# A change to a kernel

A Trainium2 kernel in raw Bass. Each change is traced through the code before it is run; then its result is given, and at the end why.

## The inputs

From the reference program:

~~~python
D_MODEL = 2048
BATCH = 1
SEQ = 256
DEPTH = 2
DEC_BATCH = 8
DEC_SEQ = 1
PAST_LEN = 2048
PAGE_SIZE = 128
N_A_LAYERS = DEPTH // 2
N_B_LAYERS = DEPTH - N_A_LAYERS
RMS_EPS = 1e-6
D_POOL = D_MODEL
POOL_WINDOWS = (2, 4, 8, 16)
N_POOL_GROUPS = len(POOL_WINDOWS)
POOL_GROUP_DIM = D_POOL // N_POOL_GROUPS
POOL_STATE = max(POOL_WINDOWS) - 1
HEAD_DIM = 128
DIL_PATTERNS = ((128, 1), (512, 4), (2048, 16))
N_DIL_GROUPS = len(DIL_PATTERNS)
HEADS_PER_GROUP = D_MODEL // 256
N_KV_HEADS = HEADS_PER_GROUP // 2
KV_DIM = N_KV_HEADS * HEAD_DIM
DIL_BLOCK = 128
MAX_WINDOW = max(w for w, _ in DIL_PATTERNS)
N_MEM = 256
MEM_HEADS = 4
MEM_HEAD_DIM = 128
MEM_DIM = MEM_HEADS * MEM_HEAD_DIM
D_FF = -(-8 * D_MODEL // (3 * 256)) * 256
kernel_name = 'yoco_pool_dilated_mem_decoder_step'
~~~

The reference program's inputs, by name, type and shape:

~~~text
x_prompt: float32 [1, 256, 2048]
x_sample: float32 [8, 1, 2048]
mem_prompt: float32 [1, 256, 2048]
state_pool: float32 [1, 8, 15, 2048]
cache_win_k: float32 [8, 2048, 4, 128]
cache_win_v: float32 [8, 2048, 4, 128]
cache_mem_k: float32 [2, 8, 256, 4, 128]
cache_mem_v: float32 [2, 8, 256, 4, 128]
norm_mix: float32 [2, 2048]
norm_mem_q: float32 [2, 2048]
norm_mem_kv: float32 [2, 2048]
norm_ffn: float32 [2, 2048]
pool_w_in: float32 [1, 2048, 2048]
pool_w_group: float32 [1, 4, 512, 512]
pool_scale: float32 [1, 2048]
pool_w_out: float32 [1, 2048, 2048]
norm_kv: float32 [2048]
w_k_shared: float32 [2048, 512]
w_v_shared: float32 [2048, 512]
dil_w_q: float32 [1, 2048, 3072]
dil_w_o: float32 [1, 1024, 2048]
mem_w_q: float32 [2, 2048, 512]
mem_w_k: float32 [2, 2048, 512]
mem_w_v: float32 [2, 2048, 512]
mem_w_o: float32 [2, 512, 2048]
ffn_w_gate: float32 [2, 2048, 5632]
ffn_w_up: float32 [2, 2048, 5632]
ffn_w_down: float32 [2, 5632, 2048]
norm_final: float32 [2048]
~~~

## The kernel

This version passes the check below. Parts that the changes do not touch are left out, as marked.

~~~python
from contextlib import ExitStack
import numpy as np
import concourse.bass as bass
from concourse import mybir
F32 = mybir.dt.float32
F32R = mybir.dt.float32r
ALU = mybir.AluOpType
ACT = mybir.ActivationFunctionType
AX = mybir.AxisListType
P = 128
D = 2048
DC = D // P
TP = 256
TS = 8
T = TP + TS
# ... lines 16 to 20 left out
NG = 3
# ... lines 22 to 25 left out
NST = 15
# ... lines 27 to 29 left out
BLK = 2048
NSPLIT = 4
PARTS = (16, 16, 12)
GAIN = {"memkv": (0, 16), "mix": (32, 48), "memq": (64, 80), "ffn": (96, 112), "kv": (128,), "final": (144,),
# ... lines 34 to 46 left out
N0, G0 = {}, {}
# ... lines 48 to 59 left out
for _l in range(2):
    CACHED += [((f"mk{_l}", i), s) for i, s in enumerate((9, 10, 5, 9))]
    CACHED += [((f"mv{_l}", i), s) for i, s in enumerate((0, 1, 2, 3))]
# ... lines 63 to 72 left out
KT0 = {"m0": 0, "m1": TS}
STORED = [64, 64, 128, 128, 192, 192]
GAINS_IN = 16 * 7
XHI = {"memkv0": 0, "mix0": 1}
XS0 = {"memq0": 0, "ffn0": 16, "kv": 32, "mix1": 48, "memq1": 64, "ffn1": 80}
# ... lines 78 to 84 stand in the diff
    with ctx:
        def sb(name, shape, dt=F32):
            return ctx.enter_context(nc.sbuf_tensor(name, shape, dt))
        def sem(name):
            return ctx.enter_context(nc.semaphore(name))
# ... lines 90 to 94 left out
        raw = sb("raw", [P, NSPLIT, BLK])
        kx = sb("kx", [P, 2 * BLK])
        x = sb("x", [P, DC, T])
        with nc.sbuf_tensor("xs", [P, DC, 2, T], F32R) as xs:
            pass
        xs_flat = sb("xs_flat", [P, DC * 2 * T])
        with nc.sbuf_tensor("hA", [P, 8, 2, T], F32R) as hA:
# ... lines 102 to 105 left out
        att = sb("att", [P, 16 * T])
# ... lines 107 to 112 left out
        ident = sb("ident", [P, P])
        ones = sb("ones", [P, P])
        gains = sb("gains", [P, 176])
        R = sb("R", [P, T])
        Rc = sb("Rc", [P, 3])
        ssq = sb("ssq", [P, 2, T])
        eps = sb("eps", [P, 1])
        small = sb("small", [P, 32])
        ssqc = sb("ssqc", [P, 6])
        memT = kx[:, :].rearrange("p (m t) -> p m t", m=DC)
        tmp = sb("tmp", [P, 2360])
        qd = att[:, 0:12 * T].rearrange("p (a g h t) -> p a g h t", a=2, g=NG, h=2)
        qm = att[:, 0:4 * T].rearrange("p (h t) -> p h t", h=NH_MEM)
        NJ = P + 1
        def sample_keys():
            return kx[:, 0:TS * NG * NJ].rearrange("p (g b j) -> p g b j", g=NG, b=TS)
        def sample_values_at(kv, g, b):
            if kv == KVH - 1:
                home, at = xs_flat, 1152 + g * 1024
            elif g == 0:
                home, at = (kx, TS * NG * NJ) if b < TS - 1 else (tmp, 2064 - (TS - 1) * P)
            else:
                home, at = ((mKT[:, 0].rearrange("p h t -> p (h t)"), mV[:, 0].rearrange("p c k -> p (c k)"))[g - 1], 0)
            return home, at + b * P
        rows_in, rows_turned = kx[:, 0:NG * MEMD], kx[:, NG * MEMD:2 * NG * MEMD]
        k_turned = nc.dram_tensor("k_turned", (NG * MEMD, TS * P), F32, kind="Internal").ap()
        def KTm(b):
            home, at = ((kx, 0), (att, 4 * T), (kx, BLK), (hA_flat, 8 * T))[b // 2]
            return home[:, at + (b % 2) * 1024:at + (b % 2 + 1) * 1024].rearrange("p (h j) -> p h j", h=NH_MEM)
        QzD = att[:, 3168:3552].rearrange("p (k g b c) -> p k g b c", k=KVH, g=NG, b=TS)
        QzM = att[:, 3936:4064].rearrange("p (b h c) -> p b h c", b=TS, h=NH_MEM)
# ... lines 144 to 146 left out
        UP = TP + 16
        U, Ta, Tb = (tmp[:, i * 2 * UP:(i + 1) * 2 * UP].rearrange("p (m t) -> p m t", m=2) for i in range(3))
        wsum = tmp[:, 6 * UP:6 * UP + 128].rearrange("p (m b) -> p m b", m=DC)
        ut = kv_flat[:, 1024:1536].rearrange("p (m t) -> p m t", m=DC)
        ut_rows = kv_flat[:, 1536:2048]
# ... lines 152 to 157 stand in the diff
        zF = xs_flat[:, 0:16 * T].rearrange("p (j m t) -> p j m t", j=8, m=2)
        gain_rows = att[:, 2048:2304]
        VT = att[:, 2048:2048 + 4 * T].rearrange("p (h t) -> p h t", h=KVH)
        S = tmp[:, 0:1152]
        def scores_of(h):
# ... lines 163 to 167 left out
        PsDf = att[:, 3552:3552 + NG * NJ]
        PsD = PsDf.rearrange("p (g j) -> p g j", g=NG)
        PTzD = att[:, 3940:4036].rearrange("p (g b c) -> p g b c", g=NG, b=TS)
        OsD = att[:, 4036:4164]
# ... lines 172 to 174 left out
        stdc = sb("stdc", [P, 3])
        sq = sb("sq", [P, 2, T])
        Vsm = sq[0:TS, :, :].rearrange("p m t -> p (m t)")[:, 0:MEMD]
        sq_flat = sq[:, :, :].rearrange("p m t -> p (m t)")
        Vrep = sq_flat[:, 0:MEMD]
        scales = tmp[:, 2064:2320].rearrange("p (i q) -> p i q", i=2)
        PsM = sq[:, :, 0:TP]
        acc = ctx.enter_context(nc.psum_tensor("acc", [P, 4, 512], F32))
        ab = ctx.enter_context(nc.psum_tensor("ab", [P, 4, 512], F32))
# ... lines 184 to 187 left out
        turned = sem("turned")
# ... lines 189 to 193 left out
        stat_ready, std_ready = sem("stat_ready"), sem("std_ready")
# ... lines 195 to 197 left out
        sq_ready, sq_added = sem("sq_ready"), sem("sq_added")
# ... lines 199 to 206 left out
        kt_ready, kt_free = sem("kt_ready"), sem("kt_free")
        qz_ready = sem("qz_ready")
        v_used = sem("v_used")
        cached_in = [sem(f"cached_in{i}") for i in range(15)]
# ... lines 211 to 216 stand in the diff
        stored = [sem("stored0"), sem("stored1")]
        out_done = sem("out_done")
        side_turned, side_free = sem("side_turned"), sem("side_free")
        vs_done = sem("vs_done")
# ... lines 221 to 272 left out
        def raw_as(slot, nk):
            return raw[:, slot, :].rearrange("p (k c) -> p k c", k=nk)
        def cached(key, j=0):
# ... lines 276 to 286 left out
            if key[0][0] == "m":
                home, at = {5: (hA_flat, 8 * T), 9: (kv_flat, 0), 10: (kx, BLK)}.get(s, (xs_flat, s * BLK))
                return home[:, at:at + BLK]
            raise KeyError(key)
        def load_cached(eng, key):
# ... lines 292 to 295 left out
            elif key == ("x", 0):
                eng.dma_start(cached(key), a["x_prompt"][0, 0:P, :]).then_inc(done, 16)
            elif key == ("x", 1):
                eng.dma_start(cached(key), a["x_prompt"][0, P:2 * P, :]).then_inc(done, 16)
            elif kind == "x":
                eng.dma_start(cached(key), a["x_sample"][:, 0, :].rearrange("b (h c) -> (b h) c", h=2)).then_inc(done, 16)
            elif kind == "state":
                rows = a["state_pool"][0].rearrange("b t c -> (b t) c")
                for j in range(2):
                    eng.dma_start(cached(key, j)[0:TS * NST, :], rows[:, 1024 * j:1024 * (j + 1)]).then_inc(done, 16)
            elif kind[0] == "m":
# ... lines 307 to 311 left out
        def landed(eng, n, half, more=0):
            eng.wait_ge(raw_in[n % NSPLIT][half], more * 4 + 16 * (n // NSPLIT + 1))
        def half_block(buf, n, half):
            return buf[:, n % NSPLIT, half * BLK // 2:(half + 1) * BLK // 2]
        def by_columns(n):
            name = [p for p, nb, _ in PHASES if nb and N0[p] <= n][-1]
            return name in ("grp", "mo0", "mo1", "f0d2", "f1d2", "doa", "dob")
# ... lines 319 to 326 stand in the diff
            return rows, dst[:, 1024 * j:1024 * (j + 1)], src, Rc[0:rows, c:c + 1]
        block = ctx.enter_context(nc.Block())
        @block.sync
        def _(eng):
            def load_block(n):
# ... lines 332 to 355 left out
            def cols(w, k0, nk, c):
# ... lines 357 to 366 left out
            while n < NBLOCKS:
                name = [p for p, nb, _ in PHASES if nb and N0[p] <= n][-1]
                if name in in_loop and n == N0[name]:
# ... lines 370 to 372 left out
                    if name[2] == "g":
                        loop_blocks(name, turns, per, lambda i, j: cols(
                            a["ffn_w_gate" if j < 2 else "ffn_w_up"][l], 8 * (j % 2), 8, i * 256 + f0 * P))
                    else:
                        loop_blocks(name, turns, per, lambda i, j: cols(
# ... lines 378 to 381 left out
                n += 1
                if n == NSPLIT:
                    load_cached(eng, ("x", 0))
                if n == NSPLIT + 2:
                    load_cached(eng, ("x", 2))
# ... lines 387 to 399 stand in the diff
            following = counter()
            def hi_half(n, half, more=0):
                landed(eng, n, half, more)
                nc.scalar.activation(half_block(whi, n, half), half_block(raw, n, half), ACT.Copy).then_inc(hi_ready, 1)
            def hi(n, more=0):
                for half in range(2):
                    hi_half(n, half, more)
            def upto(n):
                while at[0] <= min(n, NBLOCKS - 1):
                    hi(at[0])
                    at[0] += 1
            def root(k, width=T, cols=0):
                eng.wait_ge(stat_ready, k)
                if width:
                    last = nc.scalar.activation(std[:, 0:width], ab[:, 3, 0:width], ACT.Sqrt, bias=eps[:, :], scale=1.0 / D)
# ... lines 415 to 421 stand in the diff
                following(eng, nb_ready)
                for out, in_, b, d in parts:
                    last = nc.scalar.activation(out, in_, ACT.Exp, bias=small[:, b:b + 1], scale=SCALE,
                                                accum_out=small[:, d:d + 1])
                last.then_inc(e_ready, 1)
            def side_copy(k, out):
                eng.wait_ge(side_turned, k + 1)
                rows, width = out.shape
                nc.scalar.copy(out, ab[0:rows, 0:2, :].rearrange("p b c -> p (b c)")[:, 0:width]).then_inc(side_free, 1)
# ... lines 431 to 435 left out
            def squares(gen, j, g):
                q = SQ0[gen]
                eng.wait_ge(acc_free, g + 1)
                if j > 1 or j and q:
                    eng.wait_ge(sq_added, 8 * q + j - 1)
                nc.scalar.activation((sq if j else ssq)[:, :, :], x[:, 2 * j:2 * j + 2, :], ACT.Square).then_inc(sq_ready, 1)
# ... lines 442 to 456 left out
            def memory_keys_turned(l, b):
                eng.wait_ge(kt_ready, KT0[f"m{l}"] + b + 1)
                src = ab[:, 0:2, :] if b < 4 else acc[:, 2 * (G0[f"mq{l}"] % 2):2 * (G0[f"mq{l}"] % 2) + 2, :]
# ... lines 460 to 469 left out
            def mem_attention(l):
# ... lines 471 to 476 left out
                def samples_exp(q):
                    softmax_exp([(PsM[:, q, :], acc[:, sc + q, 0:TP], 16 + q, 20 + q)])
# ... lines 479 to 532 left out
            eng.dma_start(ident[:, :], a["c_ident"]).then_inc(ident_in, 16)
# ... lines 534 to 538 left out
            eng.wait_ge(turned, TURN0["memload0"] + 2)
# ... lines 540 to 566 left out
            nc.scalar.activation(stdc[:, 0:2], ssqc[:, 0:2], ACT.Sqrt, bias=eps[:, :], scale=1.0 / D).then_inc(std_ready, 1)
# ... lines 568 to 588 left out
            for gi in range(4):
                upto(N0["grp"] + gi + 2)
                for j in range(2):
# ... lines 592 to 594 left out
                    for m in range(2):
                        c = GAIN["scale"][0] + 4 * gi + 2 * j + m
                        last = nc.scalar.activation(zF[:, 2 * gi + j, m, :], acc[:, 2 * (g % 2) + m, 0:T], ACT.Copy, scale=gains[:, c:c + 1])
# ... lines 598 to 613 left out
            for m in range(0, DC, 2):
# ... lines 615 to 621 left out
            def dil_exp(h):
                c = 2 * (h == NH - 1)
                softmax_exp([(part, part, c + i, 4 + c + i) for i, part in enumerate(scores_of(h))])
# ... lines 625 to 634 left out
            def last_scales(h):
                eng.wait_ge(inverse_ready, h - 5)
                for i in range(2):
                    d = 12 + 2 * (h == NH - 1) + i
                    last = nc.scalar.activation(scales[:, i, :], ident[:, :], ACT.Copy, scale=small[:, d:d + 1])
# ... lines 640 to 666 left out
            high_items("ffn1", 1)
            ffn(1)
            for j in range(8):
                upto(N0["f1d2"] + 3 * (j // 2) + 4)
                squares("final", j, G0["f1d2"] + j)
# ... lines 672 to 678 stand in the diff
                rows, dst, src, r = output_item(k)
                nc.scalar.activation(dst, src, ACT.Copy, scale=r).then_inc(y_out[1], 1)
        @block.tensor
        def _(eng):
            mm = nc.tensor.matmul
# ... lines 684 to 689 left out
            def products(out, s, col, tile, first, last):
                hi_, lo_ = tile
                w_hi, w_lo = whi[:, s, col:col + P], wlo[:, s, col:col + P]
                mm(out, w_hi, hi_, start=first, stop=False)
                mm(out, w_hi, lo_, start=False, stop=False)
                return mm(out, w_lo, hi_, start=False, stop=last)
# ... lines 696 to 704 left out
            def pair_item(n, g, nb, tile, ready=None, nmore=0, gmore=0, width=T, after_first=None, halves=None):
                item_free(g, gmore)
                for i in range(nb):
                    for k in range(8):
                        if k % 4 == 0:
                            block_ready(n + i, k // 4, nmore)
                        if ready is not None:
                            ready(8 * i + k)
                        for m in range(2):
                            last = products(acc[:, 2 * (g % 2) + m, 0:width], (n + i) % NSPLIT, k * 256 + m * P,
# ... lines 715 to 721 left out
            def pair_phase(name, items, nb, tile, ready=None, width=T, after_first=None):
                for j in range(items):
                    pair_item(N0[name] + nb * j, G0[name] + j, nb, tile, ready if j == 0 else None, width=width,
                              after_first=after_first if j == 0 else None)
            def pair_loop(name, turns, items, tile, ready=None):
                with eng.Fori(0, turns) as i:
                    for j in range(items):
                        pair_item(N0[name] + 2 * j, G0[name] + j, 2, tile, ready if j == 0 else None,
                                  nmore=2 * items * i, gmore=items * i)
            def quad_item(n, g, nb, tile, ready, after_first=None):
                for i in range(nb):
                    block_ready(n + i, 1)
                    for m in range(4):
                        if i == 0 and m % 2 == 0:
                            item_free(g + m // 2)
                        for k in range(4):
                            if m == 0 and ready is not None:
                                ready(4 * i + k)
                            last = products(acc[:, 2 * ((g + m // 2) % 2) + m % 2, 0:T], (n + i) % NSPLIT,
# ... lines 741 to 743 left out
            def value_phase(name, tile, ready, after=None, after_block=0):
                n, g = N0[name], G0[name]
                item_free(g)
                for i in range(4):
                    s = (n + i) % NSPLIT
                    for k in range(4):
                        if k % 2 == 0:
                            eng.wait_ge(hi_ready, 2 * (n + i) + k // 2 + 1)
                        if ready is not None:
                            ready(4 * i + k)
                        w_hi = whi[:, s, k * 512:(k + 1) * 512]
                        for c in range(2):
                            x_hi, x_lo = (part[:, c * P:(c + 1) * P] for part in (tile or xtile)(4 * i + k))
                            mm(acc[:, 2 * (g % 2) + c, :], x_hi, w_hi, start=i == k == 0, stop=False)
                            mm(acc[:, 2 * (g % 2) + c, :], x_lo, w_hi, start=False, stop=False)
                    for k in range(4):
# ... lines 760 to 762 left out
                        for c in range(2):
                            x_hi = (tile or xtile)(4 * i + k)[0][:, c * P:(c + 1) * P]
                            last = mm(acc[:, 2 * (g % 2) + c, :], x_hi, w_lo, start=False, stop=i == 3 and k == 3)
# ... lines 766 to 769 left out
            def side_turn(k, parts):
                if k:
                    eng.wait_ge(side_free, k)
                for rows, j, n, src in parts:
                    last = nc.tensor.transpose(ab[0:rows, j // 4, (j % 4) * P:(j % 4) * P + n],
                                               src, ident[0:src.shape[0], 0:src.shape[0]])
                last.then_inc(side_turned, 1)
            def turn_item(g, parts):
                item_free(g)
                for rows, j, n, src in parts:
                    last = nc.tensor.transpose(acc[0:rows, 2 * (g % 2) + j // 4, (j % 4) * P:(j % 4) * P + n],
                                               src, ident[0:src.shape[0], 0:src.shape[0]])
                last.then_inc(turned, 1)
            def row_statistics(k, d, samples):
                eng.wait_ge(diag_ready, d)
                for c in range(2):
                    last = mm(ab[:, 3, c * P:(c + 1) * P], ones[:, :], sq_flat[:, c * P:(c + 1) * P], start=True, stop=True)
                if samples:
                    last = mm(ab[:, 3, TP:T], ones[:, :], ssq[:, 0, 0:TS], start=True, stop=True)
                last.then_inc(stat_ready, 1)
            def statistics(gen):
                q = SQ0[gen]
# ... lines 792 to 803 stand in the diff
                sc, vo = 2 * (g % 2), 2 * ((g + 1) % 2)
                def scores(h):
                    eng.wait_ge(acc_free, g + h // 2 + 1)
                    if h == 0:
                        eng.wait_ge(kt_free, k0 + 4)
                    if h >= 2:
                        eng.wait_ge(e_ready, E0[f"m{l}"] + h - 1)
                    for q in range(2):
                        last = mm(ab[:, h % 2, q * TP:(q + 1) * TP], qm[:, h, q * P:(q + 1) * P], mKT[:, l, h, :],
                                  start=True, stop=True)
                    last.then_inc(s_ready, 1)
                def turn_probabilities(h):
                    following(eng, p_ready)
                    for k in range(2):
                        for q in range(2):
                            last = nc.tensor.transpose(ab[:, 2, k * TP + q * P:k * TP + (q + 1) * P],
                                                       Pm[:, h % 2, q, k * P:(k + 1) * P], ident[:, :])
                    last.then_inc(t_ready, 1)
                def weigh(h):
# ... lines 823 to 825 left out
                    out = acc[:, vo + 1, 0:TP] if h % 2 else ab[:, 3, 0:TP]
                    for k in range(2):
                        last = mm(out, mV[:, l, k, h * P:(h + 1) * P], PTm[:, k, :], start=k == 0, stop=k == 1)
                    last.then_inc(o_ready, 1)
                def turn_keys(b):
# ... lines 831 to 834 left out
                    elif b:
                        eng.wait_ge(kt_free, k0 + b)
                    rows = cached(key).rearrange("p (b k c) -> p b k c", b=2, k=2)
                    for h in range(NH_MEM):
                        for k in range(2):
                            j = 2 * h + k
                            dst = (ab[:, j // 4] if b < 4 else acc[:, sc + j // 4])[:, (j % 4) * P:(j % 4 + 1) * P]
                            last = nc.tensor.transpose(dst, rows[:, b % 2, k, h * P:(h + 1) * P], ident[:, :])
                    last.then_inc(kt_ready, 1)
                def sample_scores(q):
                    eng.wait_ge(qz_ready, l + 1)
                    eng.wait_ge(kt_free, k0 + TS)
                    for h in range(NH_MEM):
                        for b in range(4 * q, 4 * q + 4):
                            r = 32 * (b % 4)
                            last = mm(acc[r:r + NH_MEM, sc + q, 0:TP], QzM[:, b, h, :], KTm(b)[:, h, :],
# ... lines 851 to 853 left out
                def turn_samples(q):
                    following(eng, p_ready)
                    for k in range(2):
                        last = nc.tensor.transpose(ab[:, q, k * P:(k + 1) * P], PsM[:, q, k * P:(k + 1) * P], ident[:, :])
                    last.then_inc(t_ready, 1)
                def sample_values(q, between=None):
# ... lines 860 to 862 left out
                    for k in range(2):
                        for h in range(NH_MEM):
                            for b in range(4 * q, 4 * q + 4):
                                rows = cached((f"mv{l}", b // 2)).rearrange("p (b k c) -> p b k c", b=2, k=2)
                                r = 32 * (b % 4)
                                last = mm(acc[r:r + NH_MEM, vo + q, 0:P], PTzM[:, k, b, h, :],
                                          rows[:, b % 2, k, h * P:(h + 1) * P], start=k == h == 0, stop=k == 1 and h == NH_MEM - 1)
# ... lines 870 to 873 left out
                def turn_outputs(q):
                    following(eng, os_ready)
                    nc.tensor.transpose(ab[:, q, TP:TP + P], Os[:, q, :], ident[:, :]).then_inc(t_ready, 1)
# ... lines 877 to 927 left out
            def dil_out(h):
# ... lines 929 to 931 left out
                mm(ab[:, head_bank(h), P:TP], V[:, 1, v], PT[:, TP:TP + P], start=False, stop=True).then_inc(o_ready, 1)
# ... lines 933 to 950 left out
            def dil_sample_values(kv):
                following(eng, pt_ready)
                eng.wait_ge(*((values_landed, 64 * (kv + 1)) if kv < KVH - 1 else (last_values, 48)))
                for g in range(NG):
                    for q in range(2):
                        for i in range(4):
                            b = 4 * q + i
                            home, at = sample_values_at(kv, g, b)
# ... lines 959 to 961 left out
            def dil_turn_outputs(kv):
                following(eng, os_ready)
                nc.tensor.transpose(ab[:, sample_bank(kv), P:2 * P], OsD, ident[:, :]).then_inc(t_ready, 1)
# ... lines 965 to 975 left out
            def last_head_out(h):
# ... lines 977 to 979 left out
                mm(ab[:, head_bank(h), P:TP], V[:, 1, v], PT[:, TP:TP + P], start=False, stop=True).then_inc(last_out, 1)
# ... lines 981 to 988 left out
            def second_products(i, k0, k1):
# ... lines 990 to 993 left out
                for m in range(2 * (i % 2), 2 * (i % 2) + 2):
                    for k in range(k0, k1):
                        last = products(acc[:, 2 * (g % 2) + m % 2, 0:T], n % NSPLIT, k * 512 + m * P, htile(4 + k), k == 0, k == 3)
# ... lines 997 to 1026 left out
            for i in range(12):
                mm(acc[:, 3, 0:P], ones[:, :], ones[:, :], start=True, stop=True)
# ... lines 1029 to 1033 left out
            def keep_busy(n):
                for _ in range(n):
                    mm(ab[:, 3, 0:P], ones[:, :], ones[:, :], start=True, stop=True)
# ... lines 1037 to 1040 left out
            nc.tensor.transpose(ab[:, 0, 0:P], gain_rows[:, 0:P], ident[:, :])
            nc.tensor.transpose(ab[:, 0, P:P + 48], gain_rows[0:48, P:2 * P], ident[0:48, 0:48]).then_inc(gains_turned, 1)
            cached_landed(eng, ("mem", 1))
            item_free(G0["memload1"])
            for m in range(8):
                last = nc.tensor.transpose(acc[:, m // 4, (m % 4) * P:(m % 4 + 1) * P],
                                           cached(("mem", 1))[:, m * P:(m + 1) * P], ident[:, :])
                if m % 4 == 3:
                    last.then_inc((first_turned, turned)[m // 4], 1)
# ... lines 1050 to 1078 left out
            def turn_output(k):
                c, j = divmod(k, 2)
                g = G0["y"] + k
                eng.wait_ge(y_ready, 4 * j + 4)
                if k < 2:
# ... lines 1084 to 1096 stand in the diff
                    g_, d_ = f"f{l}g{part}", f"f{l}d{part}"
                    turns = PARTS[part] // 2
                    if part == 0:
                        pair_item(N0[g_], G0[g_], 2, xtile, xs_wait(f"ffn{l}"), after_first=lambda: statistics(f"ffn{l}"))
                        pair_item(N0[g_] + 2, G0[g_] + 1, 2, xtile)
# ... lines 1102 to 1109 left out
                    else:
                        for q in range(4):
                            if l == 1 and q == 3:
                                turn_output(2)
# ... lines 1114 to 1122 left out
            def turn_shared(k, of, g):
                eng.wait_ge(acc_free, g + 2)
                side_turn(SIDE[k], [(P, 4 * c + h, P, of[:, h, c * P:(c + 1) * P]) for c in range(2) for h in range(KVH)])
            def turn_shared_samples(k, of):
                side_turn(SIDE[k] + 1, [(TS, h, P, of[:, h, TP:T]) for h in range(KVH)])
# ... lines 1128 to 1145 left out
            dil_last()
            pair_phase("doc", 4, 1, htile)
            mem_layer(1)
            eng.wait_ge(y_ready, 4)
            turn_output(0)
# ... lines 1151 to 1159 stand in the diff
            at = [0]
            following = counter()
            def lo(n, more=0):
                for half in range(2):
                    eng.wait_ge(hi_ready, more * 2 + (2 * n + half + 1))
                    v.tensor_tensor(half_block(wlo, n, half), half_block(raw, n, half), half_block(whi, n, half).bitcast(F32),
                                    ALU.subtract).then_inc(lo_ready, 1)
            def upto(n):
                while at[0] <= min(n, NBLOCKS - 1):
                    lo(at[0])
                    at[0] += 1
            def block_used(n, more=0, half=2):
                eng.wait_ge(half_used, more * 2 + (2 * n + half))
            def banks(g, width=T):
                return acc[:, 2 * (g % 2):2 * (g % 2) + 2, 0:width]
            def columns(g):
                return acc[:, 2 * (g % 2):2 * (g % 2) + 2, :].rearrange("p b (s c) -> p (b s) c", c=P)
            def twice(ap):
                return ap.rearrange("p (o t) -> p o t", o=1).to_broadcast([P, 2, ap.shape[1]])
            def rms(k, width=T, cols=0, signal=None):
                eng.wait_ge(std_ready, k + 1)
                if width:
                    v.reciprocal(R[:, 0:width], std[:, 0:width])
# ... lines 1183 to 1189 stand in the diff
            def split_x(gain, m0, width=T):
                def dst(m, part):
                    return xs[:, m, part, 0:width]
                for m in (m0, m0 + 1):
                    v.tensor_scalar(dst(m, 0), x[:, m, 0:width], gains[:, gain + m:gain + m + 1], None, ALU.mult)
                eng.drain()
                for m in (m0, m0 + 1):
                    v.scalar_tensor_tensor(out=dst(m, 1), in0=x[:, m, 0:width], scalar=gains[:, gain + m:gain + m + 1],
                                           in1=dst(m, 0).bitcast(F32), op0=ALU.mult, op1=ALU.subtract).then_inc(xs_ready, 1)
# ... lines 1199 to 1204 left out
            def add_x(g, m0):
                dst = x[:, m0:m0 + 2, :]
                v.tensor_tensor(dst, banks(g), dst, ALU.add).then_inc(acc_free, 1)
            def final_tiles(m0):
                eng.drain()
                for m in (m0, m0 + 1):
                    c = GAIN["final"][0] + m
                    last = v.tensor_scalar(xg[:, m, :], x[:, m, :], gains[:, c:c + 1], None, ALU.mult)
                last.then_inc(y_ready, 1)
            def split_h(h, t, src, tn=2):
# ... lines 1215 to 1219 left out
            v.memset(ones[:, :], 1.0).then_inc(ones_ready, 1)
            v.memset(eps[:, :], EPS)
            v.memset(ab[:, :, :], 0.0).then_inc(zeros_ready, 1)
            def memory_turned(g, c, j):
                eng.wait_ge(turned, g + 1)
# ... lines 1225 to 1228 left out
            v.tensor_copy(memT[:, 0:4, P:2 * P], acc[:, 0, :].rearrange("p (s c) -> p s c", c=P)).then_inc(first_copied, 1)
            eng.wait_ge(turned, G0["memload1"] + 1)
            v.tensor_copy(memT[:, 4:8, P:2 * P], acc[:, 1, :].rearrange("p (s c) -> p s c", c=P)).then_inc(acc_free, 1)
# ... lines 1232 to 1242 left out
            def diagonals(c0):
# ... lines 1244 to 1249 left out
                for c in range(2):
                    last = v.tensor_scalar(sq_flat[:, c * P:(c + 1) * P], ident[:, :], ssqc[:, c0 + c:c0 + c + 1], None, ALU.mult)
# ... lines 1252 to 1256 left out
            def memory_values(l):
                g = G0[f"memv{l}"]
                block_used(N0[f"memv{l}"] + 3)
                for c in range(2):
                    last = v.tensor_scalar(mV[:, l, c, :], acc[:, 2 * (g % 2) + c, :], Rc[:, c:c + 1], None, ALU.mult)
# ... lines 1262 to 1273 left out
            def state_turned(j):
                eng.wait_ge(side_turned, SIDE["st"] + j + 1)
                for q in range(2):
                    w = 2 << (2 * j + q)
                    rows = side_columns[:, 4 * q:4 * q + 4, 0:TS * NST].rearrange("p s (b t) -> p s b t", t=NST)
# ... lines 1279 to 1307 left out
            eng.wait_ge(stat_ready, STAT["mem"])
# ... lines 1309 to 1312 left out
            v.tensor_reduce(ssq[:, 0, 0:TS], squares.rearrange("p m b -> p b m"), AX.X, ALU.add).then_inc(diag_ready, 1)
# ... lines 1314 to 1337 left out
            for j in range(8):
# ... lines 1339 to 1356 left out
                for i in range(gi + 1):
                    dst, first = (Ta, Tb)[i % 2], 2 * step - 1
# ... lines 1359 to 1405 left out
            def samples_out(bank, heads, q):
                src = bank.rearrange("p (m r) -> p r m", r=32)[:, 0:heads, :]
                dst = [hA[:, 0:heads, part, TP + 4 * q:TP + 4 * q + 4] for part in range(2)]
# ... lines 1409 to 1411 left out
            def mem_attention(l):
# ... lines 1413 to 1439 left out
                def samples_turned(q):
                    following(eng, t_ready)
                    cols = ab[:, q, 0:2 * P].rearrange("p (k m r) -> p k m r", k=2, r=32)
                    dst = PTzM.rearrange("p k b h c -> p k b (h c)")
# ... lines 1444 to 1446 left out
                def samples_rows(q):
                    eng.wait_ge(v_used, VU0[f"m{l}"] + 4 * q + 4)
                    v.tensor_copy(Os[:, q, :], acc[:, 2 * ((g + 1) % 2) + q, 0:P]).then_inc(os_ready, 1)
# ... lines 1450 to 1504 left out
            def ffn(l, gen):
                for part in range(3):
# ... lines 1507 to 1538 left out
                    if part < 2:
                        nd, gd = N0[f"f{l}d{part}"], G0[f"f{l}d{part}"]
                        with eng.Fori(0, 4) as i:
                            for j in range(2):
# ... lines 1543 to 1545 left out
                                dst = x[:, bass.ds(4 * i + 2 * j, 2), :]
                                v.tensor_tensor(dst, banks(gd + j), dst, ALU.add).then_inc(acc_free, 1)
# ... lines 1548 to 1635 left out
            def dil_samples_turned(bank=3):
                following(eng, t_ready)
                cols = ab[:, bank, 0:NG * P].rearrange("p (g i r) -> p g i r", g=NG, r=32)
# ... lines 1639 to 1647 left out
            def dil_samples_out(kv, bank=3):
                following(eng, t_ready)
                src = ab[:, bank, P:2 * P].rearrange("p (i q h) -> p q h i", q=16, h=2)[:, 0:2]
                dst = [hA[:, 2 * kv:2 * kv + 2, part, TP:T].rearrange("p h (q i) -> p q h i", q=2) for part in range(2)]
                v.tensor_copy(dst[0], src)
                eng.drain()
                v.tensor_tensor(dst[1], src, dst[0].bitcast(F32), ALU.subtract).then_inc(h_ready, 1)
# ... lines 1655 to 1679 left out
            for hp in range(4):
                for j in range(6):
                    n, g = N0["dq"] + 6 * hp + j, G0["dq"] + 3 * hp + j // 2
                    upto(n + 2)
                    if j % 2:
                        block_used(n)
                        dst = qd[:, hp % 2, j // 2]
                        v.tensor_tensor(dst, banks(g), twice(R[:, :]), ALU.mult).then_inc(acc_free, 1)
                        eng.drain()
                        for q in range(2):
                            v.tensor_copy(QzD[:, hp, j // 2, 4 * q:4 * q + 4, 2 * q:2 * q + 2],
                                          dst[:, :, TP + 4 * q:TP + 4 * q + 4].rearrange("p h b -> p b h"))
                    if j == 5:
                        v.tensor_copy(sample_keys()[:, :, :, P],
                                      KT[:, hp, TP:T].rearrange("p (o b) -> p o b", o=1).to_broadcast([P, NG, TS]))
# ... lines 1695 to 1699 left out
            def last_inverses(h):
                d = 12 + 2 * (h == NH - 1)
                following(eng, e_ready)
                v.reciprocal(small[:, d:d + 2], small[:, d - 8:d - 6]).then_inc(inverse_ready, 1)
# ... lines 1704 to 1738 left out
                if j in (1, 3):
                    upto(N0["doc"] + j // 2 + 1)
                if j > 3:
                    upto(N0["doc"] + min(j - 1, 5))
# ... lines 1743 to 1750 stand in the diff
        @block.gpsimd
        def _(eng):
            gp = nc.gpsimd
            def add_squares(gen):
                q = SQ0[gen]
                for j in range(1, 7 if gen == "final" else 8):
                    eng.wait_ge(sq_ready, 8 * q + j + 1)
                    gp.tensor_tensor(ssq[:, :, :], ssq[:, :, :], sq[:, :, :], ALU.add).then_inc(sq_added, 1)
                    eng.drain()
                if gen != "final":
                    gp.tensor_tensor(ssq[:, 0, :], ssq[:, 0, :], ssq[:, 1, :], ALU.add).then_inc(sq_added, 1)
# ... lines 1762 to 1780 left out
            def quadrant(rows, j, first=0, n=32):
                return rows[32 * j + first:32 * j + first + n, :]
            def store_keys(dst, rows, done):
                for j in range(4):
                    eng.dma_start(dst[:, :, 32 * j:32 * j + 32].rearrange("(b t) h d -> t h b d", t=32),
                                  quadrant(rows, j).rearrange("t (h b d) -> t h b d", h=4, d=32)).then_inc(done, 16)
            for j, name in enumerate(("norm_mem_kv", "norm_mix", "norm_mem_q", "norm_ffn")):
# ... lines 1788 to 1793 left out
            for j in range(4):
                src = [quadrant(ut_rows, j, r, n).rearrange("t (m d) -> t m d", d=32) for r, n in ((0, NST), (NST, TS))]
                dst = [rows.rearrange("t (m d) -> t m d", d=P)[:, :, 32 * j:32 * j + 32]
                       for rows in (pool_p[0, 0], pool_s[0, :, NST - 1, :])]
                for k in range(2):
                    eng.dma_start(dst[k], src[k]).then_inc(stored[j % 2], 16)
# ... lines 1800 to 1804 left out
            def natural_rows(of, g, cols, b):
                return of[b, PAST - WIN_KEYS * DILS[g]:PAST].rearrange("(p q) h d -> p q (h d)", q=DILS[g])[:, 0, cols]
            for b in range(TS):
# ... lines 1808 to 1812 left out
                for j in range(4):
                    dst = k_turned.rearrange("(x t) (b j s) -> t b j x s", t=32, j=4, s=32)[:, b, j]
                    eng.dma_start(dst, quadrant(rows_turned, j).rearrange("t (x s) -> t x s", s=32)).then_inc(keys_stored, 16)
# ... lines 1816 to 1819 left out
            def load_values(kv):
                for g, d in enumerate(DILS):
                    src = a["cache_win_v"][:, PAST - WIN_KEYS * d:PAST, kv, :].rearrange("b (p q) d -> p q b d", q=d)[:, 0]
                    for b0, b1 in ((0, TS - 1), (TS - 1, TS)) if g == 0 and kv < KVH - 1 else ((0, TS),):
                        home, at = sample_values_at(kv, g, b0)
                        eng.dma_start(home[:, at:at + (b1 - b0) * P].rearrange("p (b d) -> p b d", d=P),
# ... lines 1826 to 1891 left out
~~~

## The check

Each version is built for the chip and then run in the instruction-level simulator with its race detector on. The run must end, and the outputs must be finite and agree with the reference within bounds. A version can fail by a data race, a semaphore race, a deadlock, NaN or inf, wrong values, a read of memory that it has not written, or a refusal by the build. The simulator fills memory that was never written with NaN and refuses most reads of bytes that still belong to an earlier tile. The race detector takes semaphore waits and drains, with what follows from them, as order. Queue order serves between TensorE's matmuls and transposes, except in the row-tile case below; on another engine it does not order a compute instruction's write after an earlier compute instruction's read, whatever the distance. It also counts as data races, when nothing orders them, two engines on one PSUM bank and 32-partition quadrant, reads included; two matmuls from different row tiles of one tiling mode into one bank and quadrant; and two Pool instructions in which different Q7 cores both read or both write the same 16 partitions, the cores being counted from each operand's start partition. A wait on an engine's compute instruction covers its earlier compute instructions. Most reads of SBUF or PSUM bytes last written under another tensor's name are refused, padding included.

## Change 1, to the kernel above

~~~diff
--- before.py
+++ after.py
@@ -78,7 +78,7 @@
 SIDE = {"xs": 0, "xt": 1, "st": 5, "vt": 7}
 SQ0 = {"memq0": 0, "ffn0": 1, "kv": 2, "memq1": 3, "ffn1": 4, "final": 5}
 STAT = {"mem": 1, "mix0": 2, "memq0": 3, "ffn0": 4, "kv": 5, "memq1": 6, "ffn1": 7, "final": 8}
-OUT_TURN = (2, 3, 1, 4, 5, 6)
+OUT_TURN = (2, 3, 1, 4, 5)
 def trunk(nc, a, o):
     (y_p, y_s, pool_p, pool_s, wk_p, wv_p, k_s, v_s, mem_k_p, mem_v_p) = o
     ctx = ExitStack()
@@ -152,6 +152,8 @@
         usm = tmp[:, 2200:2216].rearrange("p (m b) -> p m b", m=2)
         us2 = tmp[:, 2216:2232].rearrange("p (m b) -> p m b", m=2)
         invc = tmp[:, 2232:2296].rearrange("p (g t) -> p g t", g=4)
+        samples_32 = att[:, 512:512 + DC * TS]
+        squares_packed = att[:, 640:640 + 4 * 4 * TS]
         stage = att[:, 0:1024]
         stage2 = att[:, 1024:2048]
         stage_u = kv_flat[:, 0:1024]
@@ -211,6 +213,7 @@
         rows_landed, keys_blocked, keys_stored = sem("rows_landed"), sem("keys_blocked"), sem("keys_stored")
         keys_landed, values_landed, last_values = sem("keys_landed"), sem("values_landed"), sem("last_values")
         y_ready = sem("y_ready")
+        samples_packed = sem("samples_packed")
         y_out = [sem("y_out0"), sem("y_out1")]
         rms_ready = sem("rms_ready")
         y_stored = sem("y_stored")
@@ -319,8 +322,10 @@
         xg = xs_flat[:, 0:DC * T].rearrange("p (m t) -> p m t", m=DC)
         def output_item(k):
             c, j = divmod(k, 2)
-            rows, dst = (P, raw[:, c, :]) if c < 2 else (TS, att[0:TS, 0:D])
             g = G0["y"] + k
+            if c == 2:
+                return 4 * TS, att[0:4 * TS, 0:512], acc[0:4 * TS, 2 * (g % 2), 0:512], Rc[0:4 * TS, 2:3]
+            rows, dst = P, raw[:, c, :]
             banks = ab if c == 1 else acc
             at = 2 * j if c == 1 else 2 * (g % 2)
             src = banks[0:rows, at:at + 2, :].rearrange("p b c -> p (b c)")
@@ -387,13 +392,15 @@
                     load_cached(eng, ("x", 1))
                 if n == NSPLIT + 3:
                     load_cached(eng, ("state", 0))
-            for c in range(3):
-                dst, src = (y_p[0, c * P:(c + 1) * P, :], raw[:, c, :]) if c < 2 else (y_s[:, 0, :], att[0:TS, 0:D])
+            for c in range(2):
+                if c == 1:
+                    eng.wait_ge(y_out[0], 3)
+                    eng.dma_start(y_s.rearrange("b o (m c) -> (b o m) c", m=4), att[0:4 * TS, 0:512]).then_inc(y_stored, 16)
                 for k in range(2):
                     eng.wait_ge(y_out[k], c + 1)
                     cols = slice(k * 1024, (k + 1) * 1024)
-                    eng.dma_start(dst[:, cols], src[:, cols]).then_inc(y_stored, 16)
-            eng.wait_ge(y_stored, 16 * 6)
+                    eng.dma_start(y_p[0, c * P:(c + 1) * P, cols], raw[:, c, cols]).then_inc(y_stored, 16)
+            eng.wait_ge(y_stored, 16 * 5)
         @block.scalar
         def _(eng):
             at = [0]
@@ -415,7 +422,7 @@
                 if cols:
                     last = nc.scalar.activation(stdc[:, 0:2], ab[:, 3, 300:302], ACT.Sqrt, bias=eps[:, :], scale=1.0 / D)
                 if cols == 3:
-                    last = nc.scalar.activation(stdc[0:TS, 2:3], ab[0:TS, 3, 302:303], ACT.Sqrt, bias=eps[0:TS, :],
+                    last = nc.scalar.activation(stdc[0:4 * TS, 2:3], ab[0:4 * TS, 3, 302:303], ACT.Sqrt, bias=eps[0:4 * TS, :],
                                                 scale=1.0 / D)
                 last.then_inc(std_ready, 1)
             def softmax_exp(parts):
@@ -672,7 +679,7 @@
             upto(NBLOCKS - 1)
             nc.scalar.preload_act_table(ACT.Sqrt)
             root(STAT["final"], 0, 3)
-            for k in range(1, 6, 2):
+            for k in (1, 3):
                 eng.wait_ge(turned, TURN0["y"] + OUT_TURN[k])
                 if k == 1:
                     eng.wait_ge(rms_ready, 1)
@@ -792,12 +799,16 @@
                 eng.wait_ge(sq_added, 8 * (q + 1))
                 mm(ab[:, 3, 0:T], ones[:, :], ssq[:, 0, :], start=True, stop=True).then_inc(stat_ready, 1)
             def final_statistics(of, first):
-                for c in range(3):
-                    tn = P if c < 2 else TS
+                for c in range(2):
                     for m in range(2):
-                        last = mm(ab[0:tn, 3, 300 + c:301 + c], of[:, m, c * P:c * P + tn], ones[:, 0:1],
+                        last = mm(ab[:, 3, 300 + c:301 + c], of[:, m, c * P:(c + 1) * P], ones[:, 0:1],
                                   start=first and c == m == 0, stop=not first and m == 1, skip_group_check=True)
-                return last
+            def final_sample_statistics():
+                eng.wait_ge(samples_packed, 2)
+                for i in range(4):
+                    last = mm(ab[0:4 * TS, 3, 302:303], squares_packed[:, 4 * TS * i:4 * TS * (i + 1)], ones[:, 0:1],
+                              start=False, stop=i == 3, skip_group_check=True)
+                last.then_inc(stat_ready, 1)
             def mem_attention(l):
                 n, g = N0[f"mq{l}"], G0[f"mq{l}"]
                 h0, k0 = H0[f"m{l}"], KT0[f"m{l}"]
@@ -1084,13 +1095,17 @@
                     item_free(g)
                 elif k == 3:
                     eng.wait_ge(std_ready, STAT["final"] + 1)
-                elif k > 3:
-                    eng.wait_ge(y_out[k % 2], 1)
-                rows, t0 = (P, c * P) if c < 2 else (TS, TP)
                 at = 2 * j if c == 1 else 2 * (g % 2)
                 for m in range(8):
-                    last = nc.tensor.transpose((ab if c == 1 else acc)[0:rows, at + m // 4, (m % 4) * P:(m % 4 + 1) * P],
-                                               xg[:, 8 * j + m, t0:t0 + rows], ident[:, :])
+                    last = nc.tensor.transpose((ab if c == 1 else acc)[:, at + m // 4, (m % 4) * P:(m % 4 + 1) * P],
+                                               xg[:, 8 * j + m, c * P:(c + 1) * P], ident[:, :])
+                last.then_inc(turned, 1)
+            def turn_output_samples():
+                eng.wait_ge(samples_packed, 1)
+                eng.wait_ge(y_out[0], 1)
+                for m in range(4):
+                    last = nc.tensor.transpose(acc[0:4 * TS, 2 * ((G0["y"] + 4) % 2), m * P:(m + 1) * P],
+                                               samples_32[:, m * 4 * TS:(m + 1) * 4 * TS], ident[:, :])
                 last.then_inc(turned, 1)
             def ffn(l):
                 for part in range(3):
@@ -1151,9 +1166,11 @@
             eng.wait_ge(sq_added, 8 * SQ0["final"] + 6)
             final_statistics(ssq, True)
             eng.wait_ge(sq_ready, 8 * SQ0["final"] + 8)
-            final_statistics(sq, False).then_inc(stat_ready, 1)
-            for k in (1, 3, 4, 5):
-                turn_output(k)
+            final_statistics(sq, False)
+            final_sample_statistics()
+            turn_output(1)
+            turn_output(3)
+            turn_output_samples()
         @block.vector
         def _(eng):
             v = nc.vector
@@ -1183,7 +1200,7 @@
                 if cols:
                     v.reciprocal(Rc[:, 0:2], stdc[:, 0:2])
                 if cols == 3:
-                    last = v.reciprocal(Rc[0:TS, 2:3], stdc[0:TS, 2:3])
+                    last = v.reciprocal(Rc[0:4 * TS, 2:3], stdc[0:4 * TS, 2:3])
                     if signal is not None:
                         last.then_inc(signal, 1)
                 eng.drain()
@@ -1743,8 +1760,16 @@
             low_tiles("memq1", DC - 2)
             mem_layer(1)
             ffn(1, None)
+            eng.wait_ge(y_ready, 8)
+            v.tensor_copy(samples_32.rearrange("p (g b m) -> p m g b", g=4, b=TS),
+                          xg[:, :, TP:T].rearrange("p (m g) b -> p m g b", g=4)).then_inc(samples_packed, 1)
+            for i, (of, ready, count) in enumerate(((ssq, sq_added, 8 * SQ0["final"] + 6), (sq, sq_ready, 8 * SQ0["final"] + 8))):
+                eng.wait_ge(ready, count)
+                out = squares_packed[:, 8 * TS * i:8 * TS * (i + 1)].rearrange("p (m b o) -> p m b o", m=2, b=TS)
+                last = v.tensor_copy(out, of[:, :, TP:T].rearrange("p m (b o) -> p m b o", o=1).to_broadcast([P, 2, TS, 4]))
+            last.then_inc(samples_packed, 1)
             rms(STAT["final"], 0, 3, rms_ready)
-            for k in range(0, 6, 2):
+            for k in (0, 2, 4):
                 eng.wait_ge(turned, TURN0["y"] + OUT_TURN[k])
                 rows, dst, src, r = output_item(k)
                 v.tensor_scalar(dst, src, r, None, ALU.mult).then_inc(y_out[0], 1)
~~~

### Trace

1. Hunks in order.
   - `OUT_TURN` loses its sixth entry.
   - Views `samples_32` (att 512..640) and `squares_packed` (att 640..768) are added.
   - Semaphore `samples_packed` is added.
   - `output_item` returns a 32-row, 512-column item for c == 2.
   - The sync queue stores y_s in one DMA, with a total of 5 stores.
   - `root` covers 32 rows of column 302, and scalar evacuates k = 1, 3.
   - `final_statistics` keeps c = 0, 1, and `final_sample_statistics` does column 302.
   - `turn_output` keeps c < 2, and `turn_output_samples` is added.
   - The PE tail is changed.
   - `rms` covers 32 rows.
   - Vector packs, then evacuates 0, 2, 4.

2. Turn counts. PE issues `turn_output(2)` inside ffn(1) at q == 3, and the printed tail issues `turn_output(0)`. The old tuple (2,3,1,4,5,6) says k = 2 comes first and k = 0 second. The two printed calls alone do not settle that order, because the line `turn_output(0)` follows `mem_layer(1)` with lines left out after it. The changed tail then issues 1, 3 and samples, so they count 3, 4 and 5. The new tuple gives k=1→3, k=3→4, k=4→5, with k=0→2 and k=2→1 untouched. The counts agree.

3. Layout of the samples. In `samples_32`, "p (g b m)" with g=4, b=8, m=4 puts element (m,g,b) at 32g+4b+m, and 4·8·4 = 128 = DC·TS. The source "p (m g) b" makes the chunk 4m+g. Transpose i of four takes columns 32i..32i+32, so g = i, and writes rows 4b+m at columns 128g+p. First trip: i=0 row 0 holds chunk 0 of sample 0. A middle case: i=2, row 13 (b=3, m=1) holds chunk 6, that is feature 768+p. The output view "b o (m c) -> (b o m) c" gives row 4·3+1 = 13 and c = 256+p, feature 512+256+p = 768+p. The last case, i=3 row 31, is chunk 15 of sample 7, columns 384..512. The strides 2048, 2048 and 512 merge. The mapping is right.

4. Squares. For i=0, `of` = ssq, written to columns 0..64 as (m,b,o) with sizes 2·8·4 = 64; for i=1, sq goes to 64..128. Matmul i takes columns 32i..32i+32, giving (ssq,m0), (ssq,m1), (sq,m0), (sq,m1), the same four terms the old code summed. Column 4b+o inside each block repeats sample b four times, so PSUM row 4b+m carries the sum of sample b, which is the row that step 3 needs. Is the repetition a legal operand? It is a step-0 read of three free dims on VectorE in SBUF, and the destination names each element once. Legal.

5. Is column 302 accumulated on a stale bit? `final_statistics(ssq, True)` starts with `start=first and c == m == 0`, M = 128, in ab bank 3. The Trainium skill's PSUM page states that such a first matmul clears the bits over the whole 2 KiB bank on the quadrants written, here all four. No later start lies between it and `final_sample_statistics`: columns 300 and 301 use False. So i=0 at column 302 overwrites and i=1..3 add. Rows 0..31 are exactly quadrant 0. Closed.

6. Who wrote what the packing reads? xg is written by `final_tiles` through xs_flat on vector, and the eighth call brings `y_ready` to 8. The vector wait `y_ready, 8` therefore orders the read after the write on its own engine. These calls must precede, since only `rms` and evacuation follow `ffn(1, None)`. For ssq, Pool's final generation adds j=1..6, ending at 8·5+6 = 46, the value awaited. For sq, scalar's j=7 square signals 40+8 = 48, also awaited. No writer of ssq or sq follows: Pool stops at j=6 for "final". PE reads them concurrently, and these SBUF reads do not conflict.

7. Are att 512..768 free on all 128 partitions when vector writes? The old code wrote only partitions 0..7 there, and later. The last printed tenant is `qm` = att[:, 0:4*T], 0..1056, written for memory layer 1; this covers the old tenant `stage`, so its stores had to finish before it. qm's readers are PE scores and the small copies for QzM, the latter ordered by `qz_ready`. Vector has since waited on results of later PE work throughout ffn(1), and a wait on a PE instruction covers its earlier ones. KTm's att part begins at 4T = 1056, QzM at 3936. Some ffn lines are left out; printed ffn lines show no att use. The evacuation target att[0:32, 0:512] ends where `samples_32` begins, so PE's read and vector's write are disjoint.

8. Do the new waits close a cycle? Vector packs before `rms`. PE waits `samples_packed` 2, then raises `stat_ready`; scalar's `root` raises `std_ready`; vector's `rms` follows. Of vector's own waits (y_ready, sq_added 46, sq_ready 48), the last rests on scalar's square j=7, which needs `acc_free` from vector's finished ffn and Pool's 46. None needs `stat_ready` 8. PE then does turns 1 and 3, and samples needs `y_out[0]` 1 from vector's k=0, which needs only turned 2 and `rms`. The chain is acyclic. `samples_packed` is raised by vector alone, in order 1 then 2.

9. PSUM for the late items. Samples write acc bank 2·((G0+4)%2), the pair of item 0, which vector read before `y_out[0]` = 1. Scalar's k=1 reads the other acc pair. Item 3 writes ab banks 2 and 3 after `std_ready` of the final root, which covers both column reads of bank 3. Vector's k=2 reads ab banks 0 and 1. `output_item(4)` reads the same bank as the transposes wrote, 4·128 = 512 columns in one bank. The removed `k > 3` wait on `y_out[1]` guarded only the dropped item 5.

10. Stores. `y_out[0]` reaches 1, 2, 3 for k = 0, 2, 4, and `y_out[1]` reaches 1, 2 for k = 1, 3. Sync waits 1/1, then 3 for y_s, then 2/2. Three is reachable without any store. The DMAs number 2+1+2 = 5, and 16·5 is awaited. Rc[0:32, 2] is written by the reciprocal of stdc[0:32, 2], which root filled from ab rows 0..31; the drain in `rms` precedes its use.

11. Weighing. No place followed to a failure. The riskiest new access is the full-partition write of att 512..768, where left-out ffn lines leave a little doubt; it is closed by `qm` being the last printed tenant and by vector's waits on later PE products. The second is column 302 without its own start, closed by the bank-wide clear of `start=first and c == m == 0`. The forecast is that the version passes.

Verdict before the run: it passes the check (chance of passing: 87 in 100).

### Result

The version passed the check. It also gave the right result on a Trainium2 chip.

## Why change 1 passed

A near version failed with a data race:

~~~text
RaceCondition: Single-core race (core 0)
READ(xs_flat) without proper synchronization with prior op WRITE(xs_flat) which is DVE instruction #1711, but this READ is only synchronized with DVE instructions through #1710.
Prior Instruction I-16286 : DVE TensorScalarPtr out=[dt.float32@xs_flat_set+3696:[[8448, 128], [1, 264]]] in=[dt.float32@x_set+3696:[[4224, 128], [1, 264]], dt.float32@gains_set+158:[[176, 128], [1, 1]]] op0=AluOpType.mult reverse0=False op1=AluOpType.bypass reverse1=False apply_transpose=False is_tensor_scalar_addr=False is_scalar_tensor_tensor=False is_tensor_tensor_scan=False negate_second_output=False 
[cut]
~~~

From that version to this one:

~~~diff
--- before.py
+++ after.py
@@ -1761,4 +1761,5 @@
             mem_layer(1)
             ffn(1, None)
+            eng.wait_ge(y_ready, 8)
             v.tensor_copy(samples_32.rearrange("p (g b m) -> p m g b", g=4, b=TS),
                           xg[:, :, TP:T].rearrange("p (m g) b -> p m g b", g=4)).then_inc(samples_packed, 1)
~~~

The place most easily broken is vector's new read of `xg[:, :, TP:T]`. `xg` is a view of `xs_flat`, written by vector itself in `final_tiles`, whose last `tensor_scalar` of each pair carries `.then_inc(y_ready, 1)`. The packing copy follows `ffn(1, None)` on the same queue, so program order alone would seem enough. It is not: the Trainium skill's VectorE page states that the flush between DVE operations does not make a same-engine read-after-write safe and measures stale reads without a semaphore; the check likewise takes only waits and drains as order.

The line that keeps it right is vector's own `eng.wait_ge(y_ready, 8)`. The eight pairs give eight increments, and a wait on an engine's compute instruction covers its earlier compute instructions.

The near version lacks only that line. Its message names a read of `xs_flat` synchronized with DVE only through #1710, while #1711, a `TensorScalarPtr` multiply into `xs_flat`, is the prior write. Offset 3696 is 14·264, and gain 158 is 144+14, so the write is chunk 14, the first of the last pair. The reading instruction is cut off; the packing copy is the likely reader, since the added wait stands directly before it and the failure went with it.

Formerly `xg` was read by TensorE behind `eng.wait_ge(y_ready, 4 * j + 4)`.

The trace in hindsight. The forecast was right. Step 6 decided it: vector's own wait on `y_ready` 8 orders the packing after the `final_tiles` writes. It did not say that queue order without that wait fails, and step 11 ranked the write into `att` as riskiest, whereas the near version's run shows the read of `xg`. Step 6 is false in "Pool adds j=1..6, ending at 8·5+6 = 46, the value awaited" only if the earlier generations fell short of 40; they give 7+1 each, five times, so it stands. Step 2 is false in "with lines left out after it": the lines after `turn_output(0)`, 1151 to 1159, stand in the diff and hold no call of `ffn`, so `ffn(1)` with its `turn_output(2)` had to come before `turn_output(0)`, and the order was settled; its counts are right. Step 7 rested on left-out ffn lines for the tenants of `att`; the pass settles that doubt for the simulator, and the chip run gave the right result.

To carry over. When a change makes VectorE read a buffer that VectorE itself has just written and only another engine read before, look for a semaphore wait or drain between the last write and the new read; queue order does not serve.
